# A change to a kernel

A Trainium2 kernel in Tile. Each change is traced through the code before it is run; then its result is given, and at the end why.

## The inputs

From the reference program:

~~~python
D_MODEL = 1024
BATCH = 1
SEQ = 512
DEPTH = 1
N_HEADS = 8
N_KV_HEADS = 2
HEAD_DIM = 64
GQA_GROUP = N_HEADS // N_KV_HEADS
ATTN_DIM = N_HEADS * HEAD_DIM
KV_DIM = N_KV_HEADS * HEAD_DIM
WINDOW = 128
ATTN_BLOCK = 128
ROT_DIM = HEAD_DIM // 4
ROPE_THETA = 500000.0
CONV_DIM = D_MODEL // 2
CONV_WIDTH = 3
SPLIT_SIZES = (ATTN_DIM, KV_DIM, KV_DIM, CONV_DIM, CONV_DIM, CONV_DIM, D_MODEL, D_MODEL)
PROJ_WIDTH = sum(SPLIT_SIZES)
SPLIT_POINTS = tuple(int(v) for v in np.cumsum(SPLIT_SIZES)[:-1])
N_GROUPS = 4
EXPERTS_PER_GROUP = 8
N_EXPERTS = N_GROUPS * EXPERTS_PER_GROUP
TOP_K = 2
D_FF_EXPERT = D_MODEL // 4
MOE_BLOCK = 128
NORM_EPS = 1e-6
MASK_VALUE = -1e30
DEPTH_2 = 2
GRID_W = 64
Q_BLOCK = 128
ROPE_THETA_2 = 10000.0
EPS = 1e-6
A_HEADS = 8
A_KV_HEADS = 2
B_HEADS = 8
B_Q_RANK = 384
B_KV_RANK = 256
B_NOPE = 64
B_ROPE = 32
B_V = 64
C_HEADS = 16
C_WIN_ROWS = 8
C_WIN_COLS = 16
D_FF = 4 * D_MODEL
A_Q = A_HEADS * HEAD_DIM
A_KV = A_KV_HEADS * HEAD_DIM
def setup_inputs(seed=0):
    out = dict(first_inputs(seed))
    for name, value in second_inputs(seed + 1).items():
        if name != "x":
            out[name + "_2"] = value
    return out
def setup_inputs(seed=0):
    import zlib
    import numpy as np
    out = dict(_drawn_inputs(seed))
    spreads = {}
    factors = {'q_norm_g': 7.567,
     'k_norm_g': 8.0,
     'attn_sink': 8.0,
     'b_router_group': 7.907,
     'b_router_expert': 5.142,
     'norm_mix_2': 4.155,
     'ev_a_q_norm_2': 8.0,
     'ev_a_k_norm_2': 8.0,
     'ev_b_q_norm_2': 8.0,
     'ev_b_kv_norm_2': 8.0,
     'od_rpb_2': 7.115}
    for name, (base, spread) in spreads.items():
        noise = np.random.default_rng([zlib.crc32(name.encode()), seed]).standard_normal(out[name].shape)
        drawn = base * np.exp(spread * noise) if base else spread * noise
        out[name] = __import__('jax').numpy.asarray(drawn.astype(out[name].dtype))
    for name, factor in factors.items():
        out[name] = (out[name] * factor).astype(out[name].dtype)
    return out
~~~

## The kernel

This version passes the check below. Parts that the changes do not touch are left out, as marked.

~~~python
from contextlib import ExitStack
import numpy as np
import concourse.bass as bass
import concourse.tile as tile
from concourse import mybir
F32 = mybir.dt.float32
F32R = mybir.dt.float32r
BF = mybir.dt.bfloat16
I32 = mybir.dt.int32
AF = mybir.ActivationFunctionType
OP = mybir.AluOpType
AX = mybir.AxisListType
T = 512
D = 1024
# ... lines 15 to 18 left out
NSPL = 4
SPL = 512
class Row:
    def __init__(self, tiles):
        self.tiles = tiles
        self.w = tiles[0].shape[1]
    def __getitem__(self, ix):
        a, b = ix[1].start, ix[1].stop
        return self.tiles[a // self.w][ix[0], a % self.w:b - a // self.w * self.w]
class Core:
    def __init__(self, ctx, tc, aps):
# ... lines 30 to 32 left out
        self.slab = ctx.enter_context(tc.tile_pool(name="slab", bufs=1))
        self.wp = ctx.enter_context(tc.tile_pool(name="wp", bufs=1))
        self.xs = ctx.enter_context(tc.tile_pool(name="xs", bufs=1, side="right"))
        self.wr = ctx.enter_context(tc.tile_pool(name="wr", bufs=1, side="right"))
        self.tmp = ctx.enter_context(tc.tile_pool(name="tmp", bufs=1, side="right"))
# ... lines 38 to 45 left out
        self.cur = 0
# ... lines 47 to 56 left out
    def add_job(self, ap, blocks, split=True, ring=0):
        j = len(self.jobs)
        self.jobs.append((ap, ring))
        gs, off = [], 0
        for w, n in blocks:
# ... lines 62 to 65 left out
            while n:
                k = min(n, SPL // w)
# ... lines 68 to 72 left out
    def _dma(self, most=None, queue=None):
        queue = queue or self.nc.sync
        while self.n_dma < (most or len(self.jobs)):
            ap, ring = self.jobs[self.n_dma]
            r = self.rings[ring]
# ... lines 78 to 81 left out
            if isinstance(t, Row):
# ... lines 83 to 93 left out
    def _split(self, upto):
        nc = self.nc
        while self.n_split < len(self.groups) and self.n_split <= upto:
            j, off, n, w, split, last = self.groups[self.n_split]
            if not split or j not in self.raw:
                break
            r = self.raw[j][:, off:off + n]
            if self.n_split in self.keep:
                h, l = self.keep[self.n_split]
            else:
                h = self.wp.tile([128, SPL], F32R, name="wh", tag="wh", bufs=NSPL)
                l = self.wp.tile([128, SPL], F32R, name="wl", tag="wl", bufs=NSPL)
            nc.scalar.copy(h[:, :n], r)
            self.spl[self.n_split] = (h, l)
            self.lows.append((self.n_split, l[:, :n], r, h[:, :n], j if last else None))
            self.n_split += 1
    def _lows(self, upto=None):
        while self.lows and (upto is None or self.lows[0][0] <= upto):
            _, l, r, h, j = self.lows.pop(0)
            self.nc.vector.tensor_sub(l, r, h)
            if j is not None:
                self._free(j)
    def blk_w(self, ahead=NSPL - 1):
        g = self.cur
        j, off, n, w, split, last = self.groups[g]
        self._lows()
        if self.blk_off == 0:
            self._split(g + ahead)
            self._lows(g)
# ... lines 123 to 125 left out
        if self.blk_off == n:
            del self.spl[g]
            self.cur += 1
            self.blk_off = 0
        return h[:, o:o + w], l[:, o:o + w]
    def take_raw(self):
        j = self.groups[self.cur][0]
        self.cur += 1
        self.n_split = self.cur
# ... lines 135 to 145 left out
    def pool(self, es, name, side="left"):
        return es.enter_context(self.tc.tile_pool(name=name, bufs=1, side=side, reuse_waits="tile"))
    def bank(self, tag="acc"):
        bufs = {"acc": 2, "S": 3, "T": 2, "O": 1}[tag]
        return self.ps.tile([128, 512], F32, name="ps" + tag, tag=tag, bufs=bufs)
    def t512(self, dt=F32, tag="t", bufs=7, pool=None):
        return (pool or self.tmp).tile([128, 512], dt, name=tag, tag=tag, bufs=bufs)
    def run(self, main):
        n = 0.0
        for _ in main:
# ... lines 156 to 176 left out
    def step(self):
        if self.side:
            try:
                next(self.side[0])
            except StopIteration:
                self.side.pop(0)
    def mm3(self, acc, wh, wl, xh, xl, first, last):
        nc = self.nc
        nc.tensor.matmul(acc, wh, xh, start=first, stop=False)
        nc.tensor.matmul(acc, wh, xl, start=False, stop=False)
        nc.tensor.matmul(acc, wl, xh, start=False, stop=last)
    def block(self, nk, xh, xl, acc, first=True, last=True, x0=0, ahead=NSPL - 1):
        for k in range(nk):
            wh, wl = self.blk_w(ahead)
            self.mm3(acc[:wh.shape[1]], wh, wl, xh[:, x0 + k], xl[:, x0 + k],
# ... lines 192 to 240 left out
    def few(self, shape, dt=F32):
        n = int(np.prod(shape))
        t = self.tmp.tile([128, 40], dt, name="few", tag="few", bufs=12)[:, :n]
# ... lines 244 to 251 left out
    def norm_tokens(self, s, n=D):
# ... lines 253 to 260 left out
        return self.rstd(t[:, :m], m, n)
    def rstd(self, t, m, n):
        a = self.few((m,))
        self.nc.vector.tensor_scalar(a, t, 1.0 / n, EPS, op0=OP.mult, op1=OP.add)
        r = self.tmp.tile([128, 4], F32, name="rcol", tag="rcol", bufs=3)[:, :m]
# ... lines 266 to 275 left out
    def row_tile(self, cols):
        out = self.tmp.tile([128, T], F32, name="rstd", tag="rstd", bufs=1)
# ... lines 278 to 281 left out
    def norm_begin(self, g0):
        H = self.slab.tile([128, NB, T], F32R, name="xh", tag="H")
        L = self.slab.tile([128, NB, T], F32R, name="xl", tag="L")
        s = self.tmp.tile([128, T], F32, name="ss", tag="ss", bufs=1)
# ... lines 286 to 289 left out
    def square(self, s, x, d, dve=False):
# ... lines 291 to 293 left out
        q = self.t512()[:, :x.shape[1]]
# ... lines 295 to 322 left out
def ffn(c, X, H, L, s, finish, halves=False):
    nc = c.nc
    c.mark("ffn")
    with c.tc.tile_pool(name="ffn", bufs=1, reuse_waits="tile") as pool:
        us = {}
        st = {}
        def evac(acc, uh, ul):
            r = c.t512()
            r2 = c.t512()
            u = c.t512()
# ... lines 333 to 356 left out
        def down(ch):
            uh, ul = us.pop(ch)
            for d in range(NB):
                acc = c.bank()
                yield from c.block(FC, uh, ul, acc)
                nc.vector.tensor_add(X[:, d], acc, X[:, d])
                if ch == 7:
                    finish(d)
        def down_halves():
            uh, ul = us.pop(7)
            ws = []
            for half in range(2):
                sl = slice(half * 256, half * 256 + 256)
                for d in range(NB):
                    acc = c.bank("S")[:, :256]
                    for f in range(FC):
                        if half == 0:
                            ws.append(c.blk_w())
                        c.mm3(acc, *ws[FC * d + f], uh[:, f, sl], ul[:, f, sl], f == 0, f == FC - 1)
# ... lines 376 to 378 left out
        def main():
            yield from up(0)
            for ch in range(8):
                if ch < 7:
                    yield from up(ch + 1)
                    yield from down(ch)
                elif halves:
                    yield from down_halves()
                else:
                    yield from down(7)
        if halves:
            keep = pool.tile([128, 2, 4, SPL], F32R, name="keep")
# ... lines 391 to 394 left out
def final(c, X, out):
# ... lines 396 to 399 left out
    def block(d, half):
        if not s:
            t = c.tmp.tile([128, T], F32, name="ss", tag="ss", bufs=1)
# ... lines 403 to 412 left out
    def scale(half, g):
        sl = slice(half * 256, half * 256 + 256)
        y = c.t512().rearrange("p (d t) -> p d t", t=256)
# ... lines 416 to 435 left out
def lay_ffn(up, down):
    u = blocks(up, 32, 8).transpose(2, 1, 0, 3).reshape(32, 128, 1024)
    dn = blocks(down, 8, 32)
    jobs = []
    order = []
    for ch in range(8):
        a = u[ch * 4:ch * 4 + 4].reshape(2, 2, 128, 1024).transpose(0, 2, 1, 3).reshape(2, 128, 2048)
        b = dn[ch * 4:ch * 4 + 4].transpose(2, 1, 0, 3).reshape(2, 4, 128, 512).transpose(0, 2, 1, 3).reshape(2, 128, 2048)
        order.append((a, b))
    jobs.append(order[0][0])
    for ch in range(8):
        if ch < 7:
            jobs.append(order[ch + 1][0])
        jobs.append(order[ch][1])
    return np.concatenate(jobs)
class Heads:
    def __init__(self, c, n, cos, sin, mask):
        self.c, self.n, self.cos, self.sin, self.mask = c, n, cos, sin, mask
        self.bank = c.bank("O")
    def take(self, acc, g, b, write):
        c, nc = self.c, self.c.nc
        z = c.t512(tag="z", bufs=4, pool=c.at)
        q = c.t512()
# ... lines 459 to 462 left out
        def turn():
            t1 = c.t512()
            t2 = c.t512()
# ... lines 466 to 499 left out
def v_tokens(c, acc, V, rcol):
    nc = c.nc
    vz = c.t512()
# ... lines 503 to 526 left out
def pairs_attn(c, units, scores, scale, pv, sink=None, lag=2, ready=None):
# ... lines 528 to 542 left out
    def t_step(u, hh, i):
# ... lines 544 to 546 left out
        p = d["p"].pop((hh, i))
        kbs = pv.kbs(i)
        t = c.bank("T")
        for m, kb in enumerate(kbs):
            o = pv.order(i, m) * 128
# ... lines 552 to 569 left out
    def f_step(u):
        d = st.pop(u)
        t = c.bank("T")
        c.pair_rows(d["rs"], t, pv.pieces)
        rb = c.t512()
# ... lines 575 to 585 left out
    while n < len(steps) or turns or ends or end:
# ... lines 587 to 595 left out
        if old:
            exps.pop(0)()
        c.scored = n == len(steps) and not exps
        if end is None and ends and c.now >= ends[0][0] + 3:
            end = f_step(ends.pop(0)[1])
# ... lines 601 to 608 left out
        if ripe and not (pv.busy and turns[0][1][1] == 1):
            x = turns.pop(0)[1]
# ... lines 611 to 615 left out
        elif not did:
# ... lines 617 to 634 left out
class WindowPV:
    def __init__(self, c, V, vcol, oh, ol, room):
        self.c, self.V, self.vcol, self.oh, self.ol, self.room = c, V, vcol, oh, ol, room
# ... lines 638 to 641 left out
    def order(self, i, m):
# ... lines 643 to 645 left out
    def alloc(self, u, hh):
        return self.room[(2 * u + hh) % 3]
# ... lines 648 to 661 left out
    def out(self, u, o, rb):
        t = self.c.t512()
# ... lines 664 to 681 left out
def window(c):
# ... lines 683 to 685 left out
    H = c.slab.tile([128, NB, T], F32R, name="xh", tag="H")
    L = c.slab.tile([128, NB, T], F32R, name="xl", tag="L")
# ... lines 688 to 693 left out
    for d in range(NB):
        g0 = GAINS["norm1"] + d
        c.split(xin[:, d], H[:, d], L[:, d], G[:, g0:g0 + 1])
        if d % 2 == 0:
            c._split(d // 2)
            c._lows()
    es1, es2, es3 = ExitStack(), ExitStack(), ExitStack()
    pool2 = c.pool(es1, "win2", "right")
    qst = pool2.tile([128, 4, 2, T], F32R, name="qst")
    oh, ol = qst[:, :, 0], qst[:, :, 1]
    chl = pool2.tile([128, 8, T], F32R, name="chl", tag="sga")
# ... lines 705 to 715 left out
    room = [pool.tile([128, 12, 128], F32, name="pt%d" % i) for i in range(3)]
    sq = pool.tile([128, 8], F32, name="sq")
    for i, r in enumerate(room):
# ... lines 719 to 742 left out
    def attn():
        yield from pairs_attn(c, range(4), scores, lambda u, hh, i: st["f"][:, i, 2 * u + hh:2 * u + hh + 1],
                              WindowPV(c, V, lambda u, hh: u // 2 * 64, oh, ol, room),
# ... lines 746 to 748 left out
    def evac(acc, out=None):
        z = c.t512(tag="z2", bufs=4, pool=pool2) if out is None else out
        nc.vector.tensor_mul(z, acc, st["rstd"])
        return z
    def conv(j, x, y):
        u = c.t512()
        cv = c.t512()
# ... lines 756 to 765 left out
    def gate(j, cv, z):
        co = c.t512()
# ... lines 768 to 770 left out
    def stats():
        s4 = c.few((4,))
        nc.vector.tensor_add(s4, sq[:, 0::2], sq[:, 1::2])
        st["rcol"] = c.rstd(s4, 4, D)
    def rows():
        st["rstd"] = c.row_tile(st["rcol"])
# ... lines 777 to 785 left out
    def main():
# ... lines 787 to 791 left out
        for m in range(6):
# ... lines 793 to 801 left out
            elif m == 5:
# ... lines 803 to 806 left out
        for j in range(4):
# ... lines 808 to 814 left out
            gate(j, cv, zs[2])
        z = c.t512()
# ... lines 817 to 827 left out
        for d in range(NB):
            acc = c.bank()
            yield from c.block(8, H, L, acc)
            if d == 0:
                st["sga"] = pool2.tile([128, 8, T], F32, name="sga", tag="sga")
# ... lines 833 to 845 left out
    def main2():
        for d in range(NB):
            acc = c.bank()
            yield from c.block(4, oh, ol, acc)
            t = c.t512()
            t2 = c.t512()
# ... lines 852 to 864 left out
def load_res(c, xr, res):
    for d, t in xr.items():
        c.nc.gpsimd.dma_start(t, res(d))
# ... lines 868 to 881 left out
        yield from c.block(7, mh, ml, accs[d], last=False)
# ... lines 883 to 885 left out
    X, xr = start()
    for acc in accs:
        yield from c.block(1, mh, ml, acc, first=False, x0=7)
# ... lines 889 to 915 left out
def l0(c, nn, accs, res, norm):
# ... lines 917 to 920 left out
    pool2 = c.pool(es, "ev2")
    qa = pool2.tile([128, 4, 2, T], F32R, name="qa")
    ob = pool2.tile([128, 4, 2, T], F32R, name="ob")
    es1 = ExitStack()
    pool = c.pool(es1, "ev")
    c.at, c.pbufs, c.pw = pool, 3, 512
# ... lines 927 to 929 left out
    room = [ptx[:, 0], ptx[:, 1], pool.tile([128, 4, T], F32, name="pt2")]
# ... lines 931 to 946 left out
    def scores_b(u, hh, i, nm, p):
# ... lines 948 to 951 left out
        qs = slice(i * 128, i * 128 + 128)
        for n, (x, y) in enumerate(((0, 0), (1, 0), (0, 1))):
            nc.tensor.matmul(t, q[:, hh, x, qs], k[:, h % 4, y], start=n == 0, stop=n == 2)
# ... lines 955 to 957 left out
    def latent(n, g0, tag, keep, after):
        ss = c.tmp.tile([128, T], F32, name="ss", tag="ss", bufs=1)
        for m in range(n):
            acc = c.bank()
            yield from c.block(8, H, L, acc)
            c.square(ss, acc, m)
            keep(m, acc, G[:, g0 + m:g0 + m + 1])
        def scale():
            t = c.bank("T")
            c.token_sums(ss, c.ones[:, 0:1], 1, t, 0)
# ... lines 968 to 978 left out
    def keep_kv(m, acc, g):
        zkv[m] = c.t512(tag="z", bufs=4, pool=pool)
# ... lines 981 to 996 left out
    def rows():
        st["rstd"] = c.row_tile(st["rcol"])
    def keep_k(r):
        st["k"] = r
    def scales():
# ... lines 1002 to 1006 left out
        heads.scale_k(st["k"], f[:, :, 0:2], kA, lambda: c.side.append(
            pairs_attn(c, range(4), scores_a, lambda u, hh, i: st["f"][:, i, 2 * u + hh:2 * u + hh + 1],
                       FullPV(c, VA, lambda u, hh: u // 2 * 64, qa[:, :, 0], qa[:, :, 1], room))))
    def main():
        c.ratio = 2.2
        for m in range(6):
# ... lines 1013 to 1022 left out
            elif m == 1:
# ... lines 1024 to 1034 left out
        nc.gpsimd.tensor_mul(csr, csr, st["rstd"])
        acc = c.bank()
        yield from c.block(8, H, L, acc)
        z = c.t512(tag="z", bufs=4, pool=pool)
        kb[0] = c.slab.tile([128, 4, 2, T], F32R, name="kb0", tag="H")
        kb[1] = c.slab.tile([128, 4, 2, T], F32R, name="kb1", tag="L")
        def rope_k(acc=acc, z=z):
            r, o = slice(64, 128), slice(0, 64)
            t = c.t512()
# ... lines 1044 to 1062 left out
        w = [c.blk_w(NSPL - 2), c.blk_w(NSPL - 2)]
        c.mark("l0 wait")
        def up(u, ahead):
            q = pool.tile([128, 2, 2, T], F32R, name="qb", tag="qb", bufs=2)
            for hh in range(2):
                acc = c.bank()
                yield from c.block(3, cq[:, 0], cq[:, 1], acc, ahead=ahead)
                z = c.t512(tag="z", bufs=4, pool=pool)
# ... lines 1071 to 1079 left out
        pv = FullPV(c, VB, lambda u, hh: (2 * u + hh) * 64, ob[:, :, 0], ob[:, :, 1], room)
# ... lines 1081 to 1083 left out
        for i in range(4):
            acc = c.bank()
            for k in range(2):
                x = [ckv[:, part, k, i * 128:i * 128 + 128] for part in range(2)]
                wh, wl = w[k]
                nc.tensor.matmul(acc, x[0], wh, start=k == 0, stop=False)
                nc.tensor.matmul(acc, x[0], wl, start=False, stop=False)
                nc.tensor.matmul(acc, x[1], wh, start=False, stop=k == 1)
# ... lines 1092 to 1096 left out
        for u in range(1, 4):
            while u >= 2 and c.started < u - 1:
                yield
            yield from up(u, NSPL - 1)
        yield from outproj(c, Cat(qa[:, :, 0], ob[:, :, 0]), Cat(qa[:, :, 1], ob[:, :, 1]),
                           lambda: 4 + pv.done, lambda: after_attn(c, es, es1, res), norm, nn)
# ... lines 1103 to 1106 left out
def after_attn(c, es, es1, res):
    xr = load_res(c, {d: c.t512() for d in range(2)}, res)
    es1.close()
    t = c.pool(es, "xr").tile([128, NB - 2, T], F32, name="xr")
    xr.update(load_res(c, {d: t[:, d - 2] for d in range(2, NB)}, res))
# ... lines 1112 to 1149 left out
class GridPV(WindowPV):
    def order(self, i, m):
# ... lines 1152 to 1167 left out
def l1(c, nn, res, norm):
# ... lines 1169 to 1172 left out
    pool2 = c.pool(es, "od2")
    oh = pool2.tile([128, 8, T], F32R, name="oh")
    ol = pool2.tile([128, 8, T], F32R, name="ol")
    es1 = ExitStack()
    pool = c.pool(es1, "od")
    c.at, c.pbufs, c.pw = pool, 4, 256
    st = {}
    room = [pool.tile([128, 14, 64], F32, name="pt%d" % i) for i in range(3)]
    qs = [pool.tile([128, 1216], F32R, name="q%d" % i) for i in range(3)]
    for x in qs:
# ... lines 1183 to 1186 left out
    V = c.xs.tile([128, 4, D], F32, name="V", tag="X")
# ... lines 1188 to 1223 left out
    def main():
        load_bias(0)
        bias(0)
        for half in range(2):
            accs = [c.bank(t) for t in (("S", "S", "S", "acc"), ("acc", "T", "T", "O"))[half]]
            for k in range(8):
                wh, wl = c.blk_w()
                for i in range(4):
                    x = [y[:, k, i * 128:i * 128 + 128] for y in (H, L)]
                    nc.tensor.matmul(accs[i], x[0], wh, start=k == 0, stop=False)
                    nc.tensor.matmul(accs[i], x[0], wl, start=False, stop=False)
                    nc.tensor.matmul(accs[i], x[1], wh, start=False, stop=k == 7)
                if half == 0 and k == 2:
                    st["rcol"] = c.norm_tokens(s)
                if half == 0 and k == 5:
                    st["rstd"] = c.row_tile(st["rcol"])
            for i in range(4):
                nc.scalar.activation(V[:, i, half * 512:half * 512 + 512], accs[i], AF.Copy,
                                     scale=st["rcol"][:, i:i + 1])
        pv = GridPV(c, V, lambda u, hh: (2 * u + hh) * 64, oh, ol, room)
        c.side.append(pairs_attn(c, range(8), scores, lambda u, hh, i: 1.0, pv, ready=lambda u: u in qk))
        c.mark("l1 pairs")
        for u in range(8):
            acc = c.bank()
            yield from c.block(8, H, L, acc)
            while c.started < u - 2:
                yield
            z = c.t512()
            nc.vector.scalar_tensor_tensor(z, acc, 0.125, st["rstd"], op0=OP.mult, op1=OP.mult)
            q = qs[u % 3]
            write_q(c, z, q[:, 64:].rearrange("p (h t) -> p h t", h=2)[:, :, :T], True)
            acc = c.bank()
            yield from c.block(8, H, L, acc)
            z = c.t512()
            nc.vector.tensor_mul(z, acc, st["rstd"])
            k = pool.tile([128, 2, 2, T], F32R, name="k", tag="k", bufs=3)
            write_k(c, z, k)
            c.later(9, lambda u=u, x=(q, k): qk.__setitem__(u, x))
        yield from outproj(c, oh, ol, lambda: pv.done, lambda: after_attn(c, es, es1, res), norm, nn)
    c.ratio = 1.7
    nn = {}
    c.run(main())
    es.close()
    return nn["x"], nn["n"][:3]
def lay_l1(i):
    o = {}
    w = i["od_w_qkv_2"][0]
    v = w[:, 2048:].reshape(2, 4, 128, 2, 512)
    o["od_v"] = v.transpose(3, 0, 2, 1, 4).reshape(4, 128, 2048)
    o["od_qk"] = mblocks(w, [x for p in range(8) for x in (p, 8 + p)], 2)
    o["od_out"] = lay_out(i["od_w_out_2"][0])
    r = np.zeros((4, 15, 4, 64), np.float32)
    r[:, :, :, 16:47] = i["od_rpb_2"][0].reshape(4, 4, 15, 31).transpose(0, 2, 1, 3)[:, ::-1, :, ::-1]
    o["rpb"] = r
    return o
def l1_constants():
    qc = np.repeat(np.arange(16), 8)[:, None]
    kc = np.arange(32)[None]
    return {"odmask": np.where((kc >= qc) & (kc < qc + 16), 0, NEG).astype(np.float32)}
NE = 32
# ... lines 1284 to 1290 stand in the diff
    order = moe_order()
    def piece(i, *ring):
        n = order[i]
        w = c.a["e_w"][n // 3]
        o = 2 * (n % 3)
        if len(ring) == 1:
            gs[n] = c.add_job(w[o:o + 2].rearrange("e p n -> p e n"), [(4096, 1)], split=False, ring=ring[0])
        else:
            gs[n] = sum((c.add_job(w[o + e], [(2048, 1)], split=False, ring=ring[e]) for e in range(2)), [])
    rooms = [(2,), (3,), (2,), (1,), (1,), (0, 0), (0, 4)]
    piece(0, 2)
    piece(4, 2)
    yield
    for i, ring in ((5, (1,)), (6, (1,)), (7, (0, 0)), (2, (6, 6)), (1, (5, 5)), (3, (3,)), (8, (0, 4))):
# ... lines 1305 to 1311 stand in the diff
    for n in order:
        c.groups += gs[n]
    yield
def moe_order():
    o = []
    for p in range(NP + 1):
        if p < NP:
            o += [3 * p, 3 * p + 1]
        if p:
            o.append(3 * p - 1)
    return o
class Moe:
    def __init__(self, c):
        self.es = ExitStack()
        self.c = c
        self.pool = pool = c.pool(self.es, "moe", "right")
        self.turns = 0
        self.xg = {}
        nc, a = c.nc, c.a
        self.rb = pool.tile([128, 36], F32, name="rb")
        self.mc = pool.tile([128, 664], F32, name="mc")
        self.wr = pool.tile([128, 8, 36], F32, name="wr")
        nc.sync.dma_start(self.wr, a["w_r"])
        nc.sync.dma_start(self.rb, a["rbias"])
        nc.sync.dma_start(self.mc, a["mcst"])
        c.rings[1] = [lambda: pool.tile([128, 4096], F32, name="ew", tag="ew", bufs=2), 2, 0]
        c._dma()
        self.wh = pool.tile([128, 8, 36], F32R, name="wrh")
        self.wl = pool.tile([128, 8, 36], F32R, name="wrl")
        self.iota = self.mc[:, 0:512]
        self.tri = pool.tile([128, 128], BF, name="tri")
        self.onesb = pool.tile([128, 128], BF, name="onesb")
        nc.gpsimd.tensor_copy(self.tri, self.mc[:, 512:640])
        nc.gpsimd.memset(self.onesb, 1.0)
        self.info = pool.tile([128, 4, NP, NI], BF, name="info")
        nc.gpsimd.memset(self.info[:, :, :, 11:12], 0.0)
        self.tok = pool.tile([128, 4, 2], BF, name="tok")
        nc.gpsimd.tensor_copy(self.tok, self.mc[:, 652:660].rearrange("p (b t) -> p b t", t=2))
        self.d4, self.d8 = self.mc[:, 640:644], self.mc[:, 644:652]
        self.hrows = c.dram.tile([T, D], F32, name="hrows")
    def norm(self):
        c, nc = self.c, self.c.nc
        s = [c.tmp.tile([128, T], F32, name="ss", tag="ss", bufs=1)]
        self.lacc = c.bank("O")
        c.split(self.wr, self.wh, self.wl)
        g0 = GAINS["norm2"]
        def done(d, xd):
            h, l = c.t512(F32R), c.t512(F32R)
            if d == NB - 1:
                c.square(s, xd, d)
            c.split(xd, h, l, c.gains[:, g0 + d:g0 + d + 1])
            if d < NB - 1:
                c.square(s, xd, d)
            else:
                self.rcol = c.norm_tokens(s)
            def pe():
                c.mm3(self.lacc[:36], self.wh[:, d], self.wl[:, d], h, l, d == 0, d == NB - 1)
                if d == NB - 1:
                    self.lg = c.t512()
                    nc.scalar.copy(self.lg[:36], self.lacc[:36])
# ... lines 1372 to 1375 left out
    def row(self, d, xd):
# ... lines 1377 to 1380 left out
        hr = c.t512()
# ... lines 1382 to 1386 left out
    def first(self, name, src, mx, desc, n):
        nc = self.c.nc
        v = self.small(name + "v", 4, n)
        nc.vector.tensor_tensor(v, src, mx[:, :, None].to_broadcast([128, 4, n]), op=OP.is_equal)
# ... lines 1391 to 1394 left out
        nc.vector.tensor_tensor(o, v, vm[:, :, None].to_broadcast([128, 4, n]), op=OP.is_equal)
        return o
    def route(self, X):
# ... lines 1398 to 1441 left out
        self.idc = self.small("idc", NP)
        self.idg = self.small("idg", NP, dt=I32)
        self.gate = self.small("gate", NP)
        self.rs = self.small("rs", NP)
        self.dest = self.small("dest", NP, dt=I32)
        self.eg, self.m1, self.m2, self.o1, self.o2, self.ogx, self.counts = eg, m1, m2, o1, o2, ogx, pt
    def gates(self):
# ... lines 1449 to 1481 left out
        r3 = self.small("r3", 4, 3, dt=BF)
        for i in range(3):
            nc.vector.tensor_copy(r3[:, :, i], rcol)
            if i < 2:
                nc.vector.tensor_sub(rcol, rcol, r3[:, :, i])
        nc.gpsimd.tensor_copy(self.info[:, :, :, 6:9], r3[:, :, None, :].to_broadcast([128, 4, NP, 3]))
        G3 = [self.info[:, :, :, i:6:3] for i in range(3)]
        Gp = Gf.rearrange("p b (n e) -> p b n e", e=2)
        nc.vector.tensor_copy(G3[0], Gp)
        nc.vector.tensor_sub(Gp, Gp, G3[0])
        nc.vector.tensor_copy(G3[1], Gp)
        nc.vector.tensor_sub(Gp, Gp, G3[1])
        nc.vector.tensor_copy(G3[2], Gp)
    def onehot(self, n, pos):
        oh = self.pool.tile([128, 4, 4, CAP], BF, name="oh", tag="oh", bufs=2)[:, :, :2 * n]
        self.c.nc.vector.tensor_tensor(oh, self.iota[:, None, None, :CAP].to_broadcast([128, 4, 2 * n, CAP]),
                                       pos[:, :, :, None].to_broadcast([128, 4, 2 * n, CAP]), op=OP.is_equal)
        return oh
    def slots(self, n, oh, idc, idg, full=False):
        c, nc = self.c, self.c.nc
        t = c.bank("T")
        self.pick(oh, t, 0, 2, [[self.tok[:, b]] * n for b in range(4)])
        si = self.pool.tile([128, 4, 2], F32, name="st", tag="st", bufs=2)[:, :n]
        nc.vector.tensor_copy(si, t[:, :2 * n].rearrange("p (a b) -> p a b", b=2))
        nc.vector.scalar_tensor_tensor(idc, si[:, :, 0], 4097.0, si[:, :, 1], op0=OP.add, op1=OP.add)
        nc.vector.tensor_scalar(idg, idc, -1.0, T - 1.0 if full else 8191.0, op0=OP.add, op1=OP.min)
    def pick(self, oh, t, o, w, cols):
        for pp in range(len(cols[0])):
            for b in range(4):
                self.c.nc.tensor.matmul(t[:, o + pp * w:o + pp * w + w],
                                        oh[:, b, 2 * pp:2 * pp + 2, :].rearrange("p e s -> p (e s)"), cols[b][pp],
                                        start=pp == 0 and b == 0, stop=b == 3, skip_group_check=True)
    def slots2(self, n, oh, info, gate, rs, idc=None, dest=None):
        c, nc = self.c, self.c.nc
        t = c.bank("T")
        self.pick(oh, t, 0, NI, [[info[:, b, pp] for pp in range(n)] for b in range(4)])
        si = self.pool.tile([128, 4, NI], F32, name="si", tag="si", bufs=2)[:, :n]
        nc.vector.tensor_copy(si, t[:, :NI * n].rearrange("p (a b) -> p a b", b=NI))
        nc.vector.tensor_reduce(gate[0:64], si[0:64, :, 0:3], axis=AX.X, op=OP.add)
        nc.vector.tensor_reduce(gate[64:128], si[64:128, :, 3:6], axis=AX.X, op=OP.add)
        nc.vector.tensor_reduce(rs, si[:, :, 6:9], axis=AX.X, op=OP.add)
        if dest is not None:
            for e, s in enumerate((slice(0, 64), slice(64, 128))):
                nc.vector.scalar_tensor_tensor(dest[s], si[s, :, 9 + e], 4095.0, idc[s], op0=OP.add, op1=OP.add)
    def gather(self, idg, p):
        if p < 2:
            self.xg[p] = self.pool2.tile([128, D], F32, name="xg%d" % p)
        xg = self.xg[p % 2]
        self.c.nc.gpsimd.indirect_dma_start(out=xg, out_offset=None, in_=self.hrows,
                                            in_offset=bass.IndirectOffsetOnAxis(ap=idg, axis=0),
                                            bounds_check=T - 1, oob_is_err=False)
        return xg
    def scatter(self, p, Y):
        self.c.nc.gpsimd.indirect_dma_start(out=self.c.yrows,
                                            out_offset=bass.IndirectOffsetOnAxis(ap=self.dest[:, p:p + 1], axis=0),
                                            in_=Y, in_offset=None, bounds_check=2 * T - 1, oob_is_err=False)
    def results(self, b, room):
        src = self.c.yrows.rearrange("(r b p) d -> b p r d", r=2, p=128)[b]
        o = 0
        for t in room.tiles:
# ... lines 1542 to 1554 stand in the diff
            x = X[:, 4 * h:4 * h + 4, b * 128:b * 128 + 128]
            nc.vector.tensor_add(x, t.rearrange("p (d t) -> p d t", t=128), x)
    def turn(self, xg):
        c, nc = self.c, self.c.nc
        xt = self.pool2.tile([128, 8, 128], F32, name="xt", tag="xt", bufs=2)
        for h in range(2):
            t = c.bank("T")
            for d in range(4):
                nc.tensor.transpose(t[:, d * 128:d * 128 + 128], xg[:, (4 * h + d) * 128:(4 * h + d) * 128 + 128], c.ident)
            g = c.gains[:, GAINS["norm2"] + 4 * h:GAINS["norm2"] + 4 * h + 4]
            nc.vector.tensor_mul(xt[:, 4 * h:4 * h + 4], t.rearrange("p (d s) -> p d s", s=128),
                                 g[:, :, None].to_broadcast([128, 4, 128]))
        return xt
    def gu(self, xt, w, rs):
        c, nc = self.c, self.c.nc
        acc = c.bank("S")
        for h in range(2):
            ws = w()
            for k in range(4):
                for e in range(2):
                    nc.tensor.matmul(acc[64 * e:64 * e + 64], xt[:, 4 * h + k, 64 * e:64 * e + 64],
                                     ws[e][:, k * 512:k * 512 + 512], start=h + k == 0, stop=h == 1 and k == 3,
                                     skip_group_check=True)
        sl = c.wp.tile([128, 256], F32, name="sl", tag="wl", bufs=NSPL)
        hd = c.wp.tile([128, 256], F32, name="hd", tag="wl", bufs=NSPL)
        nc.scalar.activation(sl, acc[:, :256], AF.Silu, scale=rs)
        nc.vector.scalar_tensor_tensor(hd, acc[:, 256:], rs, sl, op0=OP.mult, op1=OP.mult)
        return hd
    def turn_hid(self, hd):
        c, nc = self.c, self.c.nc
        t = c.bank("T")
        for f in range(2):
            nc.tensor.transpose(t[:, f * 128:f * 128 + 128], hd[:, f * 128:f * 128 + 128], c.ident)
        ht = c.wp.tile([128, 2, 128], F32, name="ht", tag="wl", bufs=NSPL)
        nc.scalar.copy(ht, t[:, :256].rearrange("p (f s) -> p f s", s=128))
        return ht
    def down(self, ht, ws, gate, Y):
        c, nc = self.c, self.c.nc
        for half in range(2):
            acc = c.bank("O" if half else "acc")
            for f in range(2):
                for e in range(2):
                    o = f * 1024 + half * 512
                    nc.tensor.matmul(acc[64 * e:64 * e + 64], ht[:, f, 64 * e:64 * e + 64], ws[e][:, o:o + 512],
                                     start=f == 0, stop=f == 1, skip_group_check=True)
            sl = slice(half * 512, half * 512 + 512)
            if len(Y) == 1:
                if half:
                    nc.vector.tensor_scalar(Y[0][:, sl], acc, gate, None, op0=OP.mult)
                else:
                    nc.scalar.activation(Y[0][:, sl], acc, AF.Copy, scale=gate)
                continue
# ... lines 1607 to 1615 stand in the diff
        acc = c.bank("S")
        n = 0
        for Y, C in slots:
            for y in Y:
                nc.tensor.matmul(acc, y[:, d * 128:d * 128 + 128], C, start=n == 0, stop=n == 2 * len(slots) - 1)
                n += 1
        nc.vector.tensor_add(X[:, d], acc, X[:, d])
    def beyond(self, X):
        c, nc, tc = self.c, self.c.nc, self.c.tc
        most = nc.values_load(self.most[0:1, 0:1], min_val=0, max_val=T, skip_runtime_bounds_check_because="a count of tokens")
        posd = c.dram.tile([NP, 128, 8], F32, name="posd")
        infod = c.dram.tile([NP, 128, 4 * NI], BF, name="infod")
        with tc.If(most > CAP):
            for b in range(4):
                nc.sync.dma_start(posd.rearrange("n p (b e) -> b p n e", e=2)[b],
                                  self.pos[:, b].rearrange("p (n e) -> p n e", e=2))
                nc.sync.dma_start(infod.rearrange("n p (b e) -> b p n e", e=NI)[b], self.info[:, b])
            with tc.For_i(0, NP, 1) as i:
                ps = self.pool.tile([128, 8], F32, name="bps")
                info = self.pool.tile([128, 4, 1, NI], BF, name="binfo")
                one = bass.ds(i, 1)
                nc.sync.dma_start(ps, posd[one].rearrange("o p n -> p (o n)"))
                nc.sync.dma_start(info.rearrange("p b o e -> p (b o e)"), infod[one].rearrange("o p n -> p (o n)"))
                for r in range(1, T // CAP):
                    nc.vector.tensor_scalar(ps, ps, -float(CAP), None, op0=OP.add)
                    idc = self.pool.tile([128, 1], F32, name="bidc")
                    idg = self.pool.tile([128, 1], I32, name="bidg")
                    gate = self.pool.tile([128, 1], F32, name="bgate")
                    rs = self.pool.tile([128, 1], F32, name="brs")
                    oh = self.onehot(1, ps.rearrange("p (b e) -> p b e", e=2))
                    self.slots(1, oh, idc, idg)
                    self.slots2(1, oh, info, gate, rs)
                    ew = c.a["e_w"]
                    turned = self.turn(self.gather(idg, 2))
                    def load(n):
                        W = c.rings[1][0]()
                        for e in range(2):
                            nc.sync.dma_start(W[:, 2048 * e:2048 * e + 2048], ew[one, 2 * n + e].rearrange("o p n -> p (o n)"))
                        return [W[:, :2048], W[:, 2048:]]
                    ws = [load(0), load(1)]
                    ht = self.turn_hid(self.gu(turned, lambda: ws.pop(0), rs))
                    wd = load(2)
                    Y = c.slab.tile([128, 2, D], F32R, name="by", tag="H")
                    self.down(ht, wd, gate, [Y[:, 0], Y[:, 1]])
                    C = c.slab.tile([128, T], F32R, name="bc", tag="L")
                    nc.vector.tensor_scalar(C, self.iota, idc, None, op0=OP.is_equal)
                    for d in range(NB):
                        self.comb(X, d, [([Y[:, 0], Y[:, 1]], C)])
    def early(self):
        return self.pool2.tile([128, 4096], F32, name="ey", tag="y0")
    def quarters(self):
        return Row([self.pool2.tile([128, D], F32, name="eq", tag="yq", bufs=4) for _ in range(2)])
def moe(c, X, nn, next_g):
    nc = c.nc
    c.mark("moe")
    m = c.moe
    m.pool2 = c.pool(m.es, "moe2")
    c.rings[3] = [m.early, 1, 0]
    c.rings[6] = [m.quarters, 2, 0]
    c._dma()
    m.route(X)
    ohs = {}
    def onehot(p, n=2):
        ohs[p] = n, m.onehot(n, m.pos[:, :, 2 * p:2 * p + 2 * n])
    def slots(p):
        n, oh = ohs[p]
        m.slots(n, oh, m.idc[:, p:p + n], m.idg[:, p:p + n], p < 2)
    def slots2(p):
        n, oh = ohs.pop(p)
        m.slots2(n, oh, m.info[:, :, p:p + n], m.gate[:, p:p + n], m.rs[:, p:p + n], m.idc[:, p:p + n], m.dest[:, p:p + n])
    gather = lambda p: m.gather(m.idg[:, p:p + 1], p)
    xg = {}
    for p in range(2):
        onehot(p, 1)
        slots(p)
        xg[p] = gather(p)
    m.gates()
    c.rings[4] = [lambda: Row([c.t512() for _ in range(4)]), 1, 0]
    turns = iter(("wh", "wl"))
    def halves():
        tag = next(turns)
        return Row([c.wp.tile([128, SPL], F32, name="we", tag=tag, bufs=NSPL) for _ in range(4)])
    c.rings[5] = [halves, 2, 0]
    c._dma(queue=nc.scalar)
    xt = {0: m.turn(xg.pop(0))}
    slots2(0)
    slots2(1)
    C = {}
    Y = {}
    held = []
    def w():
        release()
        j, r = c.take_raw()
        held.append(j)
        if len(c.jobs[j][0].shape) == 3:
            return [r[:, :2048], r[:, 2048:]]
        j, r2 = c.take_raw()
        held.append(j)
        return [r, r2]
# ... lines 1715 to 1721 stand in the diff
    for p in range(NP + 1):
        if p < NP:
            hd = m.gu(xt.pop(p), w, m.rs[:, p:p + 1])
            release()
        if p == 0:
            slots(2)
            slots2(2)
        if p + 2 < NP:
            xg[p + 2] = gather(p + 2)
        if p + 1 < NP and p < 1:
# ... lines 1732 to 1770 stand in the diff
        if p < 6:
            onehot(2 * p + 4)
    m.beyond(X)
    c.mark("lastcomb")
    nn = c.norm_begin(next_g)
    accs = [c.bank(), c.bank()]
    c._split(c.cur + 1)
# ... lines 1778 to 1784 stand in the diff
        if d >= 2:
            for acc in accs:
                for _ in c.block(1, *nn[:2], acc, first=d == 2, last=d == NB + 1, x0=d - 2):
                    pass
    m.es.close()
    return nn[:3], accs
def lay_moe(i):
    o = {}
    wr = np.concatenate([i["w_router_group"][0], i["w_router_expert"][0]], axis=1)
    o["w_r"] = wr.reshape(8, 128, 36).transpose(1, 0, 2)
    o["rbias"] = np.broadcast_to(np.concatenate([i["b_router_group"][0], i["b_router_expert"][0]]), (128, 36))
    gu = np.concatenate([i["w_gate_e"][0], i["w_up_e"][0]], axis=2)
    gu = gu.reshape(NP, 2, 2, 4, 128, 512).transpose(0, 2, 1, 4, 3, 5).reshape(NP, 4, 128, 2048)
    dn = i["w_down_e"][0].reshape(NP, 2, 2, 128, 1024).transpose(0, 1, 3, 2, 4).reshape(NP, 2, 128, 2048)
    o["e_w"] = np.concatenate([gu, dn], axis=1)
    return o
def moe_constants():
    m = np.zeros((128, 664), np.float32)
    p = np.arange(128)
    m[:, :512] = 1 + np.arange(512)
    m[:, 512:640] = p[:, None] < p[None]
    m[:, 640:644] = [4, 3, 2, 1]
    m[:, 644:652] = [8, 7, 6, 5, 4, 3, 2, 1]
    for b in range(4):
        m[:, 652 + 2 * b] = p
        m[:, 653 + 2 * b] = 128 * b - 4096
    return {"mcst": m}
def feat3(w):
    return np.concatenate([feat(r) for r in w], axis=1)
def perm(x):
    return x.reshape(x.shape[:-1] + (8, 64)).swapaxes(-1, -2).reshape(x.shape)
def mblocks(w, order, per):
    kb = w.shape[0] // 128
    b = w.reshape(kb, 128, -1, 128).transpose(2, 1, 0, 3)[order]
    n = len(order) // per
    return b.reshape(n, per, 128, kb * 128).transpose(0, 2, 1, 3).reshape(n, 128, per * kb * 128)
def lay_out(w, early=4):
    b = w.reshape(8, 128, 8, 128).transpose(2, 0, 1, 3)
    order = [(d, k) for k in range(7) for d in range(2)] + [(d, k) for d in range(2, early) for k in range(7)]
    order += [(d, 7) for d in range(early)] + [(d, k) for d in range(early, 8) for k in range(8)]
    return np.stack([b[d, k] for d, k in order]).reshape(4, 16, 128, 128).transpose(0, 2, 1, 3).reshape(4, 128, 2048)
def alternate(o):
    o[0] = o[0].reshape(128, 2, 8, 128).transpose(0, 2, 1, 3).reshape(128, -1)
    return o
def lay_window(i):
    w = i["w_in"][0]
    o = {}
    o["w_in_a"] = alternate(mblocks(w, [4, 0, 1, 2, 3, 5, 10, 14, 6, 11, 15, 7, 12, 16, 8, 13, 17, 9], 2))
    o["w_gccp"] = np.concatenate([mblocks(w, list(range(26, 34)), 1),
                                  mblocks(i["w_conv_proj"][0], list(range(8)), 1)], axis=2)
    o["w_in_g"] = mblocks(w, list(range(18, 26)), 2)
    o["w_ap"] = mblocks(i["w_attn_proj"][0], list(range(8)), 4)
    o["w_out"] = lay_out(i["w_out"][0], 2)
    xT = i["x"][0].T.reshape(8, 128, 512).transpose(1, 0, 2)
    o["xT"] = xT
    o["xN"] = i["x"][0].reshape(4, 128, 1024).transpose(1, 0, 2).reshape(128, 4096)
    o["xP"] = perm(xT)
    return o
def lay_gains(i):
    two = lambda v: np.concatenate([v, v])[:, None]
# ... lines 1845 to 1855 left out
def constants():
# ... lines 1857 to 1864 left out
    wc, ws = np.ones((64, T), np.float32), np.zeros((64, T), np.float32)
    wc[:16], ws[:16] = c, s
    o["wcos"], o["wsin"] = np.tile(wc, (2, 1)), np.tile(ws, (2, 1))
# ... lines 1868 to 1882 left out
def body(ctx, tc, a):
# ... lines 1884 to 1894 left out
    c.yrows = c.dram.tile([2 * T, D], F32, name="yrows")
    c.xdr = c.dram.tile([128, NB, T], F32, name="xdr")
    c.xdr2 = c.dram.tile([128, NB, T], F32, name="xdr2")
    X, nn = window(c)
    nn, accs = moe(c, X, nn, GAINS["mix0"])
    X, nn = l0(c, nn, accs, lambda d: c.xdr[:, d], lambda: c.norm_begin(GAINS["ffn0"]))
# ... lines 1901 to 1907 left out
    X, nn = l1(c, box["n"][:3], lambda d: c.xdr2[:, d], lambda: c.norm_begin(GAINS["ffn1"]))
    ffn(c, X, *nn, final(c, X, a["out"]), halves=True)
def kernel(**inputs):
# ... lines 1911 to 1919 left out
    o = r.results[0]["out"].transpose(1, 0, 2).reshape(D, 64, 8)
    return np.ascontiguousarray(o.transpose(2, 1, 0).reshape(1, T, D))
~~~

## The check

Each version is built for the chip and then run in the instruction-level simulator with its race detector on. The run must end, and the outputs must be finite and agree with the reference within bounds. A version can fail by a data race, a semaphore race, a deadlock, NaN or inf, wrong values, a read of memory that it has not written, or a refusal by the build. The simulator fills memory that was never written with NaN and refuses most reads of bytes that still belong to an earlier tile. Tile gives a tile its slot at its first write; tiles of one tag take their slots in the order in which the code first writes them, while other ready work may be reordered; a deadlock over slots is found when the kernel is built.

## Change 1, to the kernel above

~~~diff
--- before.py
+++ after.py
@@ -1284,7 +1284,7 @@
 NP = 16
 CAP = 64
 NI = 12
-NS = 12
+NS = 14
 DROWS = 4
 def moe_jobs(c):
     gs = {}
@@ -1305,7 +1305,7 @@
         piece(i, *ring)
     for i in range(9, len(order)):
         ring = rooms.pop(0)
-        if ring == (3,) and i > order.index(3 * NS + 3):
+        if ring == (3,) and i > order.index(3 * NS - 1):
             ring = rooms.pop(0)
         rooms.append(ring)
         piece(i, *ring)
@@ -1542,13 +1542,14 @@
             self.c.nc.gpsimd.dma_start(t, src[:, o // D, o % D:o % D + room.w])
             o += room.w
         return room
+    def sum_results(self, room):
+        for h in range(2):
+            r = room[:, h * 512:h * 512 + 512]
+            self.c.nc.gpsimd.tensor_add(r, r, room[:, D + h * 512:D + h * 512 + 512])
     def add_results(self, X, b, room):
         c, nc = self.c, self.c.nc
         for h in range(2):
-            r = room[:, h * 512:h * 512 + 512]
-            nc.vector.tensor_add(r, r, room[:, D + h * 512:D + h * 512 + 512])
-        for h in range(2):
-            t = c.bank("T")
+            t = c.bank("TS"[b % 2])
             for d in range(4):
                 o = h * 512 + d * 128
                 nc.tensor.transpose(t[:, d * 128:d * 128 + 128], room[:, o:o + 128], c.ident)
@@ -1607,9 +1608,8 @@
             nc.scalar.activation(Y[0][:, sl], acc, AF.Copy, scale=gate)
             nc.vector.scalar_tensor_tensor(Y[1][:, sl], acc, gate, Y[0][:, sl], op0=OP.mult, op1=OP.subtract)
     def spread(self, p):
-        c = self.c
-        C = c.t512(F32R) if p >= NP - 2 else c.tmp.tile([128, T], F32R, name="C", tag=("rstd", "ss")[p % 2], bufs=1)
-        c.nc.vector.tensor_scalar(C, self.iota, self.idc[:, p:p + 1], None, op0=OP.is_equal)
+        C = self.c.t512(F32R)
+        self.c.nc.vector.tensor_scalar(C, self.iota, self.idc[:, p:p + 1], None, op0=OP.is_equal)
         return C
     def comb(self, X, d, slots):
         c, nc = self.c, self.c.nc
@@ -1715,7 +1715,7 @@
     def release():
         while held:
             c._free(held.pop(0))
-    comb = lambda qs, d: m.comb(X, d, [(Y[q], C[q]) for q in qs])
+    comb = lambda q, d: m.comb(X, d, [(Y[q], C[q])])
     c.mark("experts")
     onehot(2)
     ht = {}
@@ -1732,39 +1732,35 @@
             xt[p + 1] = m.turn(xg.pop(p + 1))
         o = p - 1
         if o == NP - 1:
-            for i in range(2):
-                m.add_results(X, 2 + i, res[i])
-        if o >= NP - 2:
+            for i in range(4):
+                m.add_results(X, i, res[i])
             for d in range(NB):
-                comb((o - 1,) if o == NP - 1 else (o - 2, o - 1), d)
+                comb(o - 1, d)
         if o >= 0:
             tile = lambda dt: m.pool2.tile([128, D], dt, name="y", tag="yq", bufs=4)
-            if o == NS:
-                y = m.pool2.tile([128, 4, D], F32R, name="y4", tag="y0")
             if o < NS:
                 Y[o] = (tile(F32),)
-            elif o < NP - 2:
-                Y[o] = (y[:, 2 * (o - NS)], y[:, 2 * (o - NS) + 1])
             else:
                 Y[o] = (tile(F32R), tile(F32R))
-            m.down(ht.pop(o), w(), m.gate[:, o:o + 1], Y[o])
+            ws = w()
+            m.down(ht.pop(o), ws, m.gate[:, o:o + 1], Y[o])
             release()
             if o < NS:
                 m.scatter(o, Y[o][0])
+            else:
+                C[o] = m.spread(o)
             if o == NS - 1:
-                rooms = (lambda: Row([c.wp.tile([128, SPL], F32, name="yr", tag="wh", bufs=NSPL) for _ in range(4)]),
-                         lambda: Row([tile(F32), tile(F32)]))
-                res = [m.results(i, rooms[i]()) for i in range(2)]
-            if o >= NS:
-                C[o] = m.spread(o)
+                y = m.pool2.tile([128, 4, D], F32, name="y4", tag="y0")
+                res = [Row([c.wp.tile([128, SPL], F32, name="yr", tag="wh", bufs=NSPL) for _ in range(4)]),
+                       Row([tile(F32), tile(F32)]), Row([y[:, 0], y[:, 1]]), Row([y[:, 2], y[:, 3]])]
+                for i in range(4):
+                    m.results(i, res[i])
+                for r in res:
+                    m.sum_results(r)
         if 1 <= p < NP - 1:
             xt[p + 1] = m.turn(xg.pop(p + 1))
         if p < NP:
             ht[p] = m.turn_hid(hd)
-        if o == NP - 3:
-            for i in range(2):
-                m.add_results(X, i, res[i])
-            res = [m.results(2 + i, rooms[i]()) for i in range(2)]
         if 1 <= p < 7:
             slots(2 * p + 2)
             slots2(2 * p + 2)
@@ -1778,7 +1774,7 @@
     c._lows()
     for d in range(NB + 2):
         if d < NB:
-            comb((NP - 1,), d)
+            comb(NP - 1, d)
         if 1 <= d <= NB:
             nn[3](d - 1, X[:, d - 1])
             nc.sync.dma_start(c.xdr[:, d - 1], X[:, d - 1])
~~~

### Trace

1. The hunks in order.
- `NS = 14`: expert pairs 0 to 13 are scattered to `yrows`; pairs 14 and 15 go through `comb`.
- `moe_jobs`: the last index allowed to use ring 3 (tag `y0`) changes.
- `sum_results`: new, pairwise adds on GpSimd over a `Row`; `add_results` keeps transposes and adds, with its bank tag alternating T and S.
- `spread`: always a `t` slot; tags `rstd` and `ss` are no longer used for C.
- `comb`: one pair per call.
- Main loop: four result rooms (`wh`, `yq`, both halves of a `y0` tile), all read back at o = 13; all `add_results` at o = 15.
- Tail: `comb(NP - 1, d)`.

2. Ring 3 against `y4`. Does a weight load still own `y0` when `y4` is first written? `moe_order` puts 3p, 3p+1, 3p-1 at indices 3p-1, 3p, 3p+1. Piece 3*14-1 = 41 therefore sits at index 43; the old bound, piece 39, sat at 38. The seven rooms start at i = 9, so `(3,)` comes up at i = 10, 17, 24, 31, 38, 45. Under either bound 38 is accepted and 45 skipped, so the job list is unchanged. Index 38 is piece 39, a gate/up piece of pair 13. It is read by `gu` at p = 13 and released. `y4` is first written at p = 14, through `results`, after that. Each later user of `y0` follows the last weight in code order, and the slot is free.

3. The `t` slots. Ring 4 holds four of the seven. `(0, 4)` occurs at i = 8, 15, 22, 29, 36, 43. Index 43 is piece 41, the down weights of pair 13. At o = 13 `ws = w()` takes it, `m.down` reads it and `release()` gives it back. `C[14]` and `C[15]` are allocated at o = 14 and 15, later. The old `spread` also put exactly p >= 14 in `t`. So at most two C tiles plus the norm tail's temporaries share the tag, with no ring 4 load remaining; no wait points forward.

4. The `yq` slots, four of them. Quarters are consumed by an early gate/up piece. Y[0] to Y[13] then rotate one tile each. At o = 13 the tag has Y10, Y11, Y12, Y13, and `Row([tile(F32), tile(F32)])` takes the places of Y10 and Y11 once scatters 10 and 11 have read them. At o = 14 the two F32R tiles replace Y12 and Y13, whose scatters were already issued. At o = 15 the two tiles need the result row's slots. Are its reads issued first? In that trip `for i in range(4): m.add_results(X, i, res[i])` stands above the allocation of Y[15], so the transposes of res[1] precede it. The chain ends with a PE read that depends only on earlier work.

5. The `wh` slots. `res[0]` takes all four. Ring 5 used four `wh` and four `wl` tiles for one early piece, consumed in the first trip. `sl`, `hd` and `ht` use `wl`, so they do not compete. The next `wh` writer printed is `c._split(c.cur + 1)` after `beyond`, behind the last `add_results`. Nothing in between needs a `wh` slot.

6. Row indexing. For `res[0]` the width is 512: D + 512 = 1536 selects tile 3, columns 0 to 512. For `res[2]` the members are `y[:, 0]` and `y[:, 1]`, each [128, 1024]: column 1024 selects member 1, columns 0 to 512; with h = 1, 512 to 1024. `results` moves `room.w` columns per member from `src[:, o // D, o % D:...]`, giving o = 0 then 1024: r = 0 then r = 1. All members of all four rooms are written before `sum_results` reads them.

7. `sum_results` on GpSimd. Both inputs and the output are float32 in SBUF, so PSUM is not touched. The in-place output equals the first input slice for slice. The Trainium skill says consecutive Pool instructions do not order the eight cores against each other; here each core reads only its own partitions, and what precedes is a DMA, whose completion Tile's tracked dependency awaits. The PE transposes read the sums as a tracked read after write too. The operands are legal.

8. DRAM order. At o = 13 `m.scatter(13, ...)` precedes the four `results`. The skill says DMAs on the same queue are not ordered, so queue order alone would not do; `yrows` is a tile of `c.dram`, so the reads carry dependencies on the indirect writes. Are rows that pairs 14 and 15 would own defined? They were unscattered before as well, together with pairs 12 and 13; now the unscattered set only shrinks. The initialisation of `yrows` lies in unprinted lines.

9. Does Pool block anything needed by its own predecessors? At p = 14 the gathers for p+2 = 16 do not run and slots stop at p < 7. Earlier gathers come before scatter 13 in code order. The queue then holds scatter 13, eight reads, eight adds, all depending on earlier work. No cycle appears.

10. PSUM. `bank("TS"[b % 2])` yields T for b = 0, 2 and S for b = 1, 3: two tiles each per call, within rotations of 2 and 3. Each is read by a vector add, then released. The four transposes write disjoint columns of one tile; output and input dtype stay float32. `comb` takes S afterwards, through the same rotation.

11. Arithmetic coverage. Pairs 0 to 13 go through `yrows`. `comb(o - 1, d)` at o = 15 takes pair 14, whose Y and C exist from o = 14. The tail takes pair 15 after `C[15]` is made at o = 15. With one pair, `n == 2 * len(slots) - 1` stops at n = 1, after two matmuls. Each pair is counted once. Scattered Y tiles have length 1, so `down` takes its F32 path; 14 and 15 take the two-part F32R path. `y4` is [128, 4, 1024] float32, 16384 bytes per partition, equal to `ey`.

12. Removed pieces: the o = NP - 3 block is replaced by the o = 15 additions, and `res` is defined at o = 13, before use. The `rstd` and `ss` tags lose users only. The riskiest access is the DMA into `y4` over the ring 3 weight, closed by the bound that stops ring 3 at i = 38. No fault emerged; the forecast is a pass, with the unprinted initialisation and any hidden use of `NS` as the remaining doubt.

Verdict before the run: it passes the check (chance of passing: 83 in 100).

### Result

The version passed the check. It also gave the right result on a Trainium2 chip.

## Why change 1 passed

A near version deadlocked:

~~~text
DeadlockException: Deadlock detected!
Tile sl_4620 (needed by I-4530, BassTileConditionalBlock from kernel.py::1628) is waiting for a slot of tag 'wl' of pool 'wp' (bufs=4); only 2 of that tag's slots are held (by wl_4498, wl_4501), but this control-flow block can't start until as many are free as its body uses.
If the tiles on a line above must be live at the same time, raise bufs= for their tag or give some of them another tag.
  line 1916, in kernel: with tile.TileContext(nc) as tc, ExitStack() as ctx:
~~~

From that version to this one:

~~~diff
--- before.py
+++ after.py
@@ -1744,7 +1744,4 @@
                 Y[o] = (tile(F32R), tile(F32R))
             ws = w()
-            if o == NP - 1:
-                c._split(c.cur + 1)
-                c._lows()
             m.down(ht.pop(o), ws, m.gate[:, o:o + 1], Y[o])
             release()
~~~

The delicate place is tag `wl` of pool `wp`, four slots, shared by the split weights of the norm tail and by `sl`, `hd` and `ht`. `beyond` opens `with tc.If(most > CAP):`, and its body calls `self.gu` and `self.turn_hid`. Each of its seven rounds (`range(1, T // CAP)`, 512 // 64 = 8) therefore writes three `wl` tiles.

The message gives the deciding rule: a control-flow block cannot start until as many slots of a tag are free as its body uses.

The passing version calls `c._split(c.cur + 1)` only after `m.beyond(X)`. No split weight for the tail then holds `wl` when the block starts.

The near version added `c._split(c.cur + 1)` and `c._lows()` under `if o == NP - 1:`, ahead of the last `m.down`. `_split` makes an `h` and an `l` for each group up to `c.cur + 1`, and `_lows` writes `l`. That fits the two holders the message names, `wl_4498` and `wl_4501`. Their readers are the `c.block` calls after `m.beyond(X)`, so the block waits for slots that only later code can free. `sl_4620` is the body's `sl`.

The new `y0`, `yq` and `wh` rooms are held apart by the order of release, add and allocation.

The trace in hindsight. The forecast was right. Steps 2, 4 and 5 carried it: ring 3 ends at i = 38, `add_results` stands above the allocation of Y[15], and `c._split(c.cur + 1)` stands behind `beyond`.

Step 5 asked only about `wh`. It never counted the `wl` tiles that the body of `tc.If` needs, which is where the near version fails.

Step 9 is false in "eight reads": `results` issues one DMA per member of a room, 4 + 2 + 2 + 2 = 10; the eight adds are right.

Step 8 left the initialisation of `yrows` to unprinted lines. The checked run and the chip result showed no fault from it, nor from a hidden use of `NS`.

To carry over. When a change moves work or tile allocations around a conditional block in Tile, count for each tag in the block's body the slots that earlier code still holds for readers placed after the block.
